# A change to a kernel

A Trainium2 kernel in Tile for eight cores. Each change is traced through the code before it is run; then its result is given, and at the end why.

## The inputs

From the reference program:

~~~python
D_MODEL = 1024
BATCH = 1
SEQ = 1024
DEPTH = 1
D_HEAD = 64
H_SB = 8
H_DSA = 8
H_IDX = 8
D_IDX = 32
SB_W = H_SB * D_HEAD
DSA_W = H_DSA * D_HEAD
IDX_QW = H_IDX * D_IDX
IN_COLS = 3 * SB_W + 3 * DSA_W + IDX_QW + D_IDX + H_IDX + 2 * D_MODEL
D_FF = 4 * D_MODEL
N_META = 16
BLOCK_Q = 128
K_SEL_MAX = 256
ROPE_THETA = 500000.0
RMS_EPS = 1e-6
kernel_name = "hybrid_stickbreak_dsa_gated"
_drawn_inputs = setup_float32
def setup_float32(seed: int = 0) -> dict:
    key = jax.random.key(0)
    ks = jax.random.split(key, 16)
    nrm = lambda k, shape, scale: jax.random.normal(k, shape, jnp.float32) * scale
    return {
        "x": nrm(ks[0], (BATCH, SEQ, D_MODEL), 1.0),
        "meta_tokens": nrm(ks[1], (N_META, D_MODEL), 1.0),
        "w_in": nrm(ks[2], (DEPTH, D_MODEL, IN_COLS), D_MODEL ** -0.5),
        "b_gate": nrm(ks[3], (DEPTH, 2 * D_MODEL), 0.1),
        "w_branch_sb": nrm(ks[4], (DEPTH, SB_W, D_MODEL), SB_W ** -0.5),
        "w_branch_dsa": nrm(ks[5], (DEPTH, DSA_W, D_MODEL), DSA_W ** -0.5),
        "w_out": nrm(ks[6], (DEPTH, D_MODEL, D_MODEL), D_MODEL ** -0.5),
        "g_mix_pre": 1.0 + nrm(ks[7], (DEPTH, D_MODEL), 0.02),
        "g_mix_post": 1.0 + nrm(ks[8], (DEPTH, D_MODEL), 0.02),
        "w_mlp_in": nrm(ks[9], (DEPTH, D_MODEL, D_FF), D_MODEL ** -0.5),
        "w_mlp_out": nrm(ks[10], (DEPTH, D_FF, D_MODEL), D_FF ** -0.5),
        "g_mlp_pre": 1.0 + nrm(ks[11], (DEPTH, D_MODEL), 0.02),
        "g_mlp_post": 1.0 + nrm(ks[12], (DEPTH, D_MODEL), 0.02),
    }
def setup_float32(seed=0):
    import zlib
    import numpy as np
    out = dict(_drawn_inputs(seed))
    spreads = {}
    factors = {'g_mix_post': 30.502, 'g_mlp_pre': 38.498, 'g_mlp_post': 63.238}
    for name, (base, spread) in spreads.items():
        noise = np.random.default_rng([zlib.crc32(name.encode()), seed]).standard_normal(out[name].shape)
        drawn = base * np.exp(spread * noise) if base else spread * noise
        out[name] = __import__('jax').numpy.asarray(drawn.astype(out[name].dtype))
    for name, factor in factors.items():
        out[name] = (out[name] * factor).astype(out[name].dtype)
    return out
def setup_inputs():
    return {k: jnp.asarray(v).astype(jnp.bfloat16) for k, v in setup_float32(0).items()}
~~~

## The kernel

This version passes the check below. Parts that the changes do not touch are left out, as marked.

~~~python
import contextlib
import numpy as np
import ml_dtypes
import concourse.bass as bass
import concourse.tile as tile
from concourse import mybir
from concourse.libnrt import PhysicalAddress, get_dma_mask_from_physical, logical_to_physical_core_id
BF = mybir.dt.bfloat16
F32 = mybir.dt.float32
AF = mybir.ActivationFunctionType
OP = mybir.AluOpType
AX = mybir.AxisListType
GROUPS = [list(range(8))]
T = 1040
NB = 9
NEG = -1e30
NIT = 13
def input_shard_spec():
    return {"x": (None, ("core_a", "core_b", "hbm"), None)}
def _tables():
    inv16 = 500000.0 ** (-np.arange(8) * (2.0 / 16))
    inv8 = 500000.0 ** (-np.arange(4) * (2.0 / 8))
# ... lines 23 to 25 left out
    def put(dst, pos, inv, at):
        h = len(inv)
        a = pos[:, None] * inv[None, :]
        dst[: len(pos), at:at + h] = np.cos(a)
        dst[: len(pos), at + h:at + 2 * h] = -np.sin(a)
        dst[: len(pos), at + 2 * h:at + 3 * h] = np.sin(a)
# ... lines 32 to 42 left out
    kt[0] = np.tile(np.cos(ang), (2, 1))
# ... lines 44 to 47 left out
def kernel(tc, ins, outs):
    nc = tc.nc
    V, S, P, G, SY = nc.vector, nc.scalar, nc.tensor, nc.gpsimd, nc.sync
# ... lines 51 to 53 left out
    with es:
        sb = es.enter_context(tc.sbuf_pool(name="sb", bufs=1))
        wk = es.enter_context(tc.sbuf_pool(name="wk", bufs=2))
        e1cm = tc.sbuf_pool(name="e1", bufs=1)
        e1 = e1cm.__enter__()
# ... lines 59 to 63 left out
        def bank(shape=(128, 512), dt=F32):
            return p1.tile(list(shape), dt, name="bank")
        def big(shape=(128, 2, 512), dt=F32):
            return p2.tile(list(shape), dt, name="big")
        def acc2():
            return p3.tile([128, 2, 512], F32, name="acc2")
        def flat(pz):
            return pz[:].rearrange("p a b -> p (a b)")
        win = ins["w_in"][0]
        x = ins["x"][0]
        def wcols(a, n):
            return win[:, a:a + n].rearrange("(k p) c -> p k c", p=128)
        xo = sb.tile([128, 1024], BF, name="xo")
        SY.dma_start(xo[:], x)
        gbc = e1.tile([128, 1024], BF, name="gbc")
        SY.dma_start(gbc[:], ins["g_mix_pre"][0:1, :].broadcast_to([128, 1024]))
        bc = sb.tile([128, 384], BF, name="bc")
        SY.dma_start(bc[:], tb["bc"][:, :])
        ident, ntri, cmask = bc[:, 0:128], bc[:, 128:256], bc[:, 256:384]
        xm = e1.tile([16, 1024], BF, name="xm")
        wix = e1.tile([128, 8, 296], BF, name="wix")
# ... lines 85 to 87 left out
        ft = sb.tile([128, 80], F32, name="ft")
        SY.dma_start(ft[:], tb["ft"][bass.ds(pid, 1)].rearrange("o p s -> (o p) s"))
        cb = e1.tile([128, T], BF, name="cb")
        SY.dma_start(cb[:], tb["cb"][bass.ds(pid, 1)].rearrange("o p s -> (o p) s"))
        wh = e1.tile([128, 8, 336], BF, name="wh")
        def wdyn(seg):
            return win[:, bass.ds(pid * 64 + seg * 512, 64)].rearrange("(k p) c -> p k c", p=128)
        def whload(j):
            SY.dma_start(wh[:, :, 64 * j:64 * j + 64], wdyn((4, 2, 5, 0, 1)[j]))
        whload(0)
        whload(1)
        def ring(f, src):
            return sb.tile([128, 4096], BF, name="wst", bufs=5)
        def hold(ap, dep):
            G.tensor_copy(ap[0:1, 0:1], dep)
        def rcols(a, dep=None):
            t = ring(None, None)
            if dep is not None:
                hold(t, dep)
            t = t[:].rearrange("p (k c) -> p k c", c=512)
            SY.dma_start(t, wcols(a, 512))
            return t
        def rrows(wname, r0, pool=None):
            if pool is None:
                t = ring(None, None)
            else:
                t = pool.tile([128, 4096], BF, name="wsu", bufs=5)
            t = t[:].rearrange("p (k c) -> p k c", c=1024)
            SY.dma_start(t, ins[wname][0][r0:r0 + 512, :].rearrange("(k p) c -> p k c", p=128))
            return t
        mhalf = sb.tile([128, 1], F32, name="mhalf")
        G.memset(mhalf[:], -0.5)
        ones = sb.tile([128, 128], BF, name="ones")
        G.memset(ones[:], -1.0)
        qz = e1.tile([128, 8, 128], BF, name="qz")
        G.memset(qz[:], 0.0)
        vds = sb.tile([128, NB, 65], BF, name="vds")
        kall = sb.tile([128, 8, T], BF, name="kall")
        qdT = sb.tile([128, 8, 128], BF, name="qdT")
        junk = sb.tile([128, T], BF, name="junk")
        ENG = {mybir.EngineType.PE, mybir.EngineType.Activation, mybir.EngineType.DVE}
        hTo = sb.tile([128, 8, 128], BF, name="hTo")
        hTx = e1.tile([128, 8, 128], BF, name="hTx")
        hTm = e1.tile([128, 8, 16], BF, name="hTm")
        kro = e1.tile([128, 4, 32], BF, name="kro")
        kxo = e1.tile([128, 128], BF, name="kxo")
        qk = e1.tile([128, 8, 32], BF, name="qk")
        wixv = e1.tile([128, 8], F32, name="wixv")
        krm = e1.tile([16, 4, 32], BF, name="krm")
        kxm = e1.tile([128, 16], BF, name="kxm")
        rt = e1.tile([128, 8, 16], F32, name="rt")
        ssq = wk.tile([128, 2], F32, name="ssq")
        ssm = wk.tile([16, 2], F32, name="ssm")
        r = wk.tile([128, 1], F32, name="rsr", bufs=4)
        rm = wk.tile([128, 1], F32, name="rsr", bufs=4)
        xg0 = wk.tile([128, 1024], BF, name="xg0", tag="xn", bufs=3)
        h = wk.tile([128, 1024], BF, name="h", tag="xn", bufs=3)
        hm2 = wk.tile([128, 1024], BF, name="hm2", tag="xn", bufs=3)
        def rope(dst, ps, np_, heads, hd, half, at, rs=None):
            t1 = wk.tile([128, 9, 2, 8], F32, name="rp1")
            t2 = wk.tile([128, 9, 2, 8], F32, name="rp2")
# ... lines 149 to 151 left out
            def tab(o):
                return ft[:np_, at + o * half:at + (o + 1) * half].unsqueeze(1).broadcast_to([np_, heads, half])
            def mul(o, i0, t):
                if rs is None:
                    V.tensor_tensor(o, i0, t, OP.mult)
                else:
                    V.scalar_tensor_tensor(o, i0, rs, t, OP.mult, OP.mult)
# ... lines 159 to 166 left out
        def trh(src, j, np_=128):
            ps = bank([128, 4, 128], BF)
            for k in range(4):
                P.transpose(ps[:, k, :np_], src[:np_, 512 * j + 128 * k:512 * j + 128 * k + 128], ident[:np_, :np_])
            return ps
        pix = big()[:, 0, :]
        def pixm(k0, k1):
            for k in range(k0, k1):
                P.matmul(pix[:, 0:256], hTx[:, k, :], wix[:, k, 0:256], start=(k == 0), stop=False, skip_group_check=True)
                P.matmul(pix[:, 256:264], hTx[:, k, :], wix[:, k, 288:296], start=False, stop=(k == 7), skip_group_check=True)
        warm = e1.tile([128, 512], BF, name="warm", tag="qsT")
        with tc.manual_schedule(engines=ENG | {mybir.EngineType.Pool}):
# ... lines 179 to 218 left out
            for _ in range(5):
                P.matmul(pw_[:, 0, :], warm[:, 0:128], warm[:], start=True, stop=True)
            qzv = qz[:].rearrange("p (b a) q -> p a b q", a=4)
            for a in range(4):
                (S.copy if a < 2 else V.tensor_copy)(qzv[32 * a:32 * a + 32, a], pk[32 * a:32 * a + 32, :, :])
        kxa = e1.tile([128, 8, 128], BF, name="kxa")
        with tc.collective(replica_groups=GROUPS, shared_outs=[kxa[:]], sems=1, stream="kx") as cc:
            n1 = cc.remote_dma_broadcast_einops(kxa[:], kxo[:], remote_sem=cc.sems[0], repeat="R p f -> S p R f")
            cc.wait_inc(cc.sems[0], n1, acquire=[kxa[:]])
        hT = [e1.tile([128, 8, 4, 128], BF, name=f"hT{j}") for j in range(2)]
        for j in range(2):
            with tc.collective(replica_groups=GROUPS, shared_outs=[hT[j][:]], sems=1, stream=f"ht{j}") as cc:
                n1 = cc.remote_dma_broadcast_einops(hT[j][:].rearrange("p r k i -> p r (k i)"),
                                                    hTo[:, 4 * j:4 * j + 4].rearrange("p k i -> p (k i)"),
                                                    remote_sem=cc.sems[0], repeat="R p f -> S p R f")
                cc.wait_inc(cc.sems[0], n1, acquire=[hT[j][:]])
        for a in (320, 328):
            hold(wh[:, 0, a:a + 1], kxo[0:1, 0:1])
        wkk = e1.tile([128, 8, 80], BF, name="wkk")
# ... lines 238 to 241 left out
        d64 = wk.tile([128, 1], BF, name="d64")
        hold(d64, hTo[0:1, 4, 0:1])
        G.memset(d64[:], 0.0)
        dep = d64[64:65, 0:1]
        G.tensor_copy(vds[64:65, 0, 0:1], dep)
        G.memset(vds[:], 1.0)
        G.tensor_copy(qdT[64:65, 0, 0:1], dep)
        G.memset(qdT[64:128], 0.0)
        kt = e1.tile([80, T], F32, name="kt")
# ... lines 251 to 254 left out
        wg = [rcols(3368 + 512 * j, hTo[0:1, 4, 0:1]) for j in range(4)]
        bg = sb.tile([4, 512], BF, name="bg")
# ... lines 257 to 259 left out
        for nm in ("g_mix_post", "g_mlp_pre", "g_mlp_post"):
            t = sb.tile([128, 1024], BF, name="b" + nm)
# ... lines 262 to 269 left out
        CH = [(0, 16, 0), (16, 512, 0), (528, 512, 1)]
        def hmov(k, c):
            c0, w, j = c
            if w == 16:
                return hTm[:, k, :]
            return hT[k // 4][:, 4 * j:4 * j + 4, k % 4, :]
        G.tensor_copy(wkk[:, :, 0:64], wh[:, :, 0:64])
        G.tensor_copy(wkk[:, :, 64:80], wh[:, :, 320:336])
        kT = sb.tile([64, T], BF, name="kT")
        vT = e1.tile([128, T], BF, name="vT")
        acc = sb.tile([128, T], F32, name="acc")
        pzs, rls = {}, {}
        def sc(h):
            pzs[h] = acc2() if h % 3 == 2 else big()
            for j in range(2):
                P.matmul(pzs[h][:, j, :], qz[:, h, :], kxa[:, 4 * j:4 * j + 4, :], start=True,
                         stop=True)
        def rlu(h):
            rls[h] = wk.tile([128, 1024], F32, name="rl")
            S.activation(rls[h][:], flat(pzs[h]), AF.Relu)
        def ac(h):
            V.scalar_tensor_tensor(acc[:, 16:T], rls[h][:], wixv[:, h:h + 1], cb[:, 16:T] if h == 0 else acc[:, 16:T],
                                   OP.mult, OP.add)
        kps = {}
        def kmm(i, k0, k1):
            c0, w, _ = CH[i]
            if k0 == 0:
                kps[i] = bank()
            for k in range(k0, k1):
                P.matmul(kps[i][:80, :w], wkk[:, k, :], hmov(k, CH[i]), start=(k == 0), stop=(k == 7))
        def kev(i):
            c0, w, _ = CH[i]
            ps = kps[i]
            ra = wk.tile([80, 512], F32, name="ra")
            rb = wk.tile([16, 512], F32, name="rb")
            S.copy(ra[:, :w], ps[:80, :w])
            S.copy(kT[:, c0:c0 + w], ps[0:64, :w])
            G.tensor_tensor(rb[:, :w], ra[64:80, :w], kt[64:80, c0:c0 + w], OP.mult)
            G.tensor_tensor(ra[0:16, :w], ra[0:16, :w], kt[0:16, c0:c0 + w], OP.mult)
            G.tensor_tensor(kT[0:16, c0:c0 + w], ra[0:16, :w], rb[:, :w], OP.add)
        with tc.manual_schedule(engines=ENG):
            S.copy(hTm[:], psm[:])
            sc(0)
            sc(1)
            rlu(0)
# ... lines 315 to 321 left out
            sc(2)
            pkm = bank([128, 16], BF)
            P.transpose(pkm[:], krm[:].rearrange("p a d -> p (a d)"), ident[:16, :16])
            S.copy(kxm[:], pkm[:])
            pst = bank([128, 8, 16])
            for h in range(8):
                P.matmul(pst[:, h, :], qz[:, h, :], kxm[:], start=True, stop=True, skip_group_check=True)
            V.scalar_tensor_tensor(rt[:], pst[:], 0.0, wixv[:].unsqueeze(2).broadcast_to([128, 8, 16]), OP.max, OP.mult)
            V.tensor_reduce(acc[:, 0:16], rt[:].rearrange("p h m -> p m h"), AX.X, OP.add)
            rlu(2)
            ac(1)
            sc(3)
# ... lines 334 to 342 left out
            sc(5)
# ... lines 344 to 351 left out
            sc(7)
# ... lines 353 to 358 left out
        mx = sb.tile([128, 4], F32, name="mx")
        steps = sb.tile([128, NIT + 2], F32, name="steps")
        cnt = sb.tile([128, 1], F32, name="cnt")
        u = sb.tile([128, 1], F32, name="u")
# ... lines 363 to 367 left out
        base = wk.tile([128, 1], F32, name="base")
        V.tensor_tensor(base[:], steps[:, 0:1], mx[:, 1:2], OP.subtract)
        e = wk.tile([128, 1], F32, name="e")
        G.memset(e[:], 0.0)
        ge = junk
        for k in range(NIT):
            V.scalar_tensor_tensor(ge[:], acc[:], e[:], base[:].broadcast_to([128, T]), OP.subtract, OP.is_ge,
                                   accum_out=cnt[:])
            nb = wk.tile([128, 1], F32, name="base")
            V.scalar_tensor_tensor(nb[:], base[:], e[:], steps[:, k + 1:k + 2], OP.add, OP.subtract)
            base = nb
            e = wk.tile([128, 1], F32, name="e")
# ... lines 380 to 384 left out
        g1 = sb.tile([128, T], BF, name="g1")
        gm = sb.tile([128, T], BF, name="gm")
        M = sb.tile([128, T], BF, name="M")
# ... lines 388 to 401 left out
        qr = e1.tile([128, 8, 64], BF, name="qr")
        prs = e1.tile([128, 8, 2, 8], F32, name="prs")
        qt = [e1.tile([128, 8, 2, 8], F32, name=f"qt{j}") for j in range(2)]
        ksT = e1.tile([128, T], BF, name="ksT")
        L8 = e1.tile([128, 1024], BF, name="L8")
        at8 = e1.tile([128, 1024], BF, name="at8")
        G.tensor_copy(ksT[64:65, 0:1], dep)
        G.memset(ksT[64:128], 0.0)
# ... lines 410 to 412 left out
        vsb = e1.tile([128, NB, 2, 64], BF, name="vsb")
# ... lines 414 to 424 left out
        vall = sb.tile([128, 8, NB * 65], BF, name="vall")
        with tc.collective(replica_groups=GROUPS, shared_outs=[kall[0:64], vall[:]], sems=1, stream="kv") as cc:
            n1 = cc.remote_dma_broadcast_einops(kall[0:64], kT[:], remote_sem=cc.sems[0], repeat="R p f -> S p R f")
            n2 = cc.remote_dma_broadcast_einops(vall[:], vds[:].rearrange("p b c -> p (b c)"), remote_sem=cc.sems[0],
                                                repeat="R p f -> S p R f")
            cc.wait_inc(cc.sems[0], n1 + n2, acquire=[kall[0:64], vall[:]])
        pq = bank()
        for k in range(8):
            P.matmul(pq[:], hTo[:, k, :], wqd[:, k, :], start=(k == 0), stop=(k == 7))
# ... lines 434 to 440 left out
        pt = bank([128, 4, 128], BF)
# ... lines 442 to 446 left out
        G.tensor_copy(kall[64:65, :, 0:1], qr[64:65, 0, 0:1].unsqueeze(1).broadcast_to([1, 8, 1]))
        for r in range(8):
            G.memset(kall[64:128, r, :], 1.0)
        tg = sb.tile([128, 2048], BF, name="tg")
        gps = {}
        def gmm(j, k0, k1):
            if k0 == 0:
                gps[j] = bank()
            for k in range(k0, min(k1, 8)):
                P.matmul(gps[j][:], hTo[:, k, :], wg[j][:, k, :], start=(k == 0), stop=False)
            if k1 == 9:
                P.matmul(gps[j][:], ident[0:4, j:j + 1].broadcast_to([4, 128]), bg[:], start=False, stop=True)
        def gev(j, bias=None):
            S.activation(tg[:, 512 * j:512 * j + 512], gps[j][:], AF.Tanh, scale=0.5, bias=zb[:] if bias is None else bias)
        gmm(0, 0, 9)
        gev(0, 0.0)
        vmb = sb.tile([128, 2, 4, 65], BF, name="vmb")
# ... lines 464 to 466 left out
        qsT = e1.tile([128, 1024], BF, name="qsT")
        for c in CH:
# ... lines 469 to 472 left out
            if w > 16:
                S.copy(qsT[:, c0 - 16:c0 - 16 + w], ps[:, :w])
            S.mul(ksT[0:64, c0:c0 + w], ps[64:128, :w], 0.125)
        def blk(b):
            return (128, 128 * b, 16 + 128 * b) if b < 8 else (128, 0, 0)
        order = list(range(7, -1, -1)) + [8]
        L, Lc = [None] * NB, [None] * NB
        def halves(q0):
            for j in (1, 0):
                s0, s1 = max(q0, 512 * j), 512 * j + 512
                if s0 < s1:
                    yield j, s0, s1
        zlast = [None]
        def zmm(pz, b, last):
            n, q0, k0 = blk(b)
            for j, s0, s1 in halves(q0):
                diag = b < 8 and s0 == q0
                zi = P.matmul(pz[:n, j, s0 - 512 * j:512], ksT[:, k0:k0 + n], qsT[:, s0:s1],
                              start=True, stop=last and not diag, skip_group_check=True)
                zlast[0] = getattr(zi, "ins", zi)
                if diag:
                    P.matmul(pz[:n, j, s0 - 512 * j:s0 - 512 * j + 128], ident, cmask,
                             start=False, stop=last, skip_group_check=True)
        for i, b in enumerate(order):
# ... lines 497 to 500 left out
            L[b] = e1.tile([128, w], BF, name=f"L{b}")
            S.activation(L[b][:n], flat(pz)[:n, q0:1024], AF.Softplus)
            if b < 7:
                Lc[b] = e1.tile([128, w - 128], BF, name=f"Lc{b}")
# ... lines 505 to 512 left out
        n, q0, k0 = blk(8)
        pz = big()
# ... lines 515 to 517 left out
        zb = sb.tile([128, 1], F32, name="zb")
        S.mul(zb[:], L8[:, 0:1], 0.0)
        nmh = sb.tile([128, 8], F32, name="nmh")
        nm2 = sb.tile([128, 8], F32, name="nm2")
        nm0 = sb.tile([128, 3], F32, name="nm0")
        tt = sb.tile([128, 8, 16], F32, name="tt")
        p3cm.__exit__(None, None, None)
        p2cm.__exit__(None, None, None)
        p5 = es.enter_context(tc.psum_pool(name="p5", bufs=2, reuse_waits="tile"))
        p2cm = tc.psum_pool(name="p2b", bufs=2, reuse_waits="tile")
        p2 = p2cm.__enter__()
        osb = [p5.tile([128, 512], F32, name="od") for _ in range(2)]
        pzs, ats, zms, zh, pes, pts, pTs, st, zt, xt = {}, {}, {}, {}, {}, {}, {}, {}, {}, {}
        pst = None
        def zp(b, mid=None):
            n, q0, k0 = blk(b)
            pz = pzs[b] = big()
            nx = 0 if b == 8 else b + 1
            for j, s0, s1 in halves(q0):
                diag = b < 8 and s0 == q0
                P.matmul(pz[:n, j, s0 - 512 * j:512], ksT[:, k0:k0 + n], qsT[:, s0:s1], start=True, stop=False,
                         skip_group_check=True)
                if diag:
                    P.matmul(pz[:n, j, s0 - 512 * j:s0 - 512 * j + 128], ident, cmask, start=False, stop=False,
                             skip_group_check=True)
                if nx < 8:
                    x0 = 128 * nx
                    if x0 >= s0 and x0 < s1:
                        P.matmul(pz[:n, j, x0 - 512 * j:x0 - 512 * j + 128], ones[:, :n], L[nx][:, 0:128],
                                 start=False, stop=False, skip_group_check=True)
                    y0 = max(x0 + 128, s0)
                    if nx < 7 and y0 < s1:
                        P.matmul(pz[:n, j, y0 - 512 * j:512], ones[:, :n], Lc[nx][:, y0 - x0 - 128:s1 - x0 - 128],
                                 start=False, stop=False, skip_group_check=True)
                P.matmul(pz[:n, j, s0 - 512 * j:512], ntri[:n, :n], L[b][:n, s0 - q0:s1 - q0],
                         start=False, stop=True, skip_group_check=True)
                if mid and j == 1:
                    mid()
        def ex(b):
            n, q0, k0 = blk(b)
            at = ats[b] = at8 if b == 8 else wk.tile([128, 1024], BF, name="at", tag="xn", bufs=3)
            m = 16 if b == 8 else 128
            S.activation(at[:m, 0:1024 - q0], flat(pzs[b])[:m, q0:1024], AF.Exp)
        def ob(b):
            n, q0, k0 = blk(b)
            for j, s0, s1 in halves(q0):
                P.matmul(osb[j][:, s0 - 512 * j:512], vsb[:n, b].rearrange("p a d -> p (a d)"), ats[b][:n, s0 - q0:s1 - q0],
                         start=(b == 7 and j == 1) or (b == 3 and j == 0), stop=(b == 8), skip_group_check=True)
        def zmt(h):
            if h % 3 < 2:
                return wk.tile([128, 1024], F32, name="rl")
            return sb.tile([128, T], F32, name="zm2", tag="acc")[:, 0:1024]
        def zmat(h):
            zt[h] = big()
            for j in range(2):
                P.matmul(zt[h][:, j, :], qdT[:, h, :], kall[:, h, 16 + 512 * j:528 + 512 * j], start=True, stop=True)
        def zmax(h):
            zms[h] = zmt(h)
            V.tensor_tensor_reduce(zms[h][:, 0:1024], flat(zt[h]), M[:, 16:T], -1.0, nm2[:, h:h + 1], OP.add, OP.min, nmh[:, h:h + 1])
        def tr(h):
            pts[h] = bank([128, 8, 128], BF)
            for b in range(8):
                P.transpose(pts[h][:, b, :], pes[h][:, 128 * b:128 * b + 128], ident)
        def evict_a(h):
            pTs[h] = lt.tile([128, 8, 128], BF, name="pT", bufs=2)
            S.copy(pTs[h][:, 0:4], pts[h][:, 0:4])
        def evict_v(h):
            V.tensor_copy(pTs[h][:, 4:8], pts[h][:, 4:8])
        def evict(h):
            pTs[h] = lt.tile([128, 8, 128], BF, name="pT", bufs=2)
            V.tensor_copy(pTs[h][:], pts[h][:])
        def zhalf(h, j):
            zh[h, j] = bank()
            P.matmul(zh[h, j][:], qdT[:, h, :], kall[:, h, 16 + 512 * j:528 + 512 * j], start=True, stop=True)
        def zhmax(h, j):
            if j == 0:
                zms[h] = zmt(h)
            V.tensor_tensor_reduce(zms[h][:, 512 * j:512 * j + 512], zh[h, j][:], M[:, 16 + 512 * j:528 + 512 * j], -1.0,
                                   nm2[:, h:h + 1] if j == 0 else nm0[:, h:h + 1], OP.add, OP.min,
                                   nm0[:, h:h + 1] if j == 0 else nmh[:, h:h + 1])
        def zexp(h):
            if h % 4 < 2:
                pes[h] = sb.tile([128, T], BF, name="pe", tag=("gm", "g1")[h % 4])
            else:
                pes[h] = lt.tile([128, 1024], BF, name="pe", bufs=2)
            S.activation(pes[h][:, 0:1024], zms[h][:, 0:1024], AF.Exp, bias=nmh[:, h:h + 1], scale=-1.0)
        with tc.manual_schedule(engines=ENG):
            gmm(1, 0, 9)
            gev(1)
            gmm(2, 0, 9)
            gev(2)
# ... lines 609 to 612 left out
            gmm(3, 0, 4)
# ... lines 614 to 616 left out
            gmm(3, 4, 9)
# ... lines 618 to 620 left out
            gev(3)
# ... lines 622 to 626 left out
            for h in range(8):
                P.matmul(pst[:, h, 0:16], qdT[:, h, :], kall[:, h, 0:16], start=True, stop=True, skip_group_check=True)
# ... lines 629 to 631 left out
            zhalf(0, 0)
            zhmax(0, 0)
# ... lines 634 to 636 left out
            zhalf(0, 1)
            zhmax(0, 1)
            zp(1, lambda: (zhalf(1, 0), zhmax(1, 0)))
            ex(1)
            zexp(0)
            ob(2)
            zhalf(1, 1)
            zhmax(1, 1)
            zp(0, lambda: (zhalf(2, 0), zhmax(2, 0)))
            ex(0)
            zexp(1)
            ob(1)
            zhalf(2, 1)
# ... lines 650 to 661 left out
            w1 = {f: lt.tile([128, 4096], BF, name="wsu", bufs=5)[:].rearrange("p (k c) -> p k c", c=512) for f in range(1, 6)}
# ... lines 663 to 665 left out
            osend = wk.tile([128, 8, 128], BF, name="osend", tag="xn", bufs=3)
            for j in range(2):
                S.copy(osend[:, 4 * j:4 * j + 4].rearrange("p s i -> p (s i)"), osb[j][:])
        def w1load(f):
            SY.dma_start(w1[f], ins["w_mlp_in"][0][:, 512 * f:512 * f + 512].rearrange("(k p) c -> p k c", p=128))
        def w1cols(f):
            w1[f] = ring(None, None)[:].rearrange("p (k c) -> p k c", c=512)
            w1load(f)
# ... lines 674 to 677 left out
        def fp(nm):
            return lt.tile([128, 1024], F32, name=nm, tag="f4", bufs=3)
        def b2(nm):
            return lt.tile([128, 1024], BF, name=nm, tag="b2", bufs=3)
        ods = [p5.tile([128, 512], F32, name="od") for _ in range(2)]
        odn = lt.tile([128, 8, 64], BF, name="odn")
        rc = lt.tile([128, 2, 4], F32, name="rc")
        odv = [t[:, 0:260].rearrange("p (h c) -> p h c", c=65) for t in ods]
        odT = lt.tile([128, 4, 128], BF, name="odT")
        m1 = b2("m1")
        def av(h):
            for b in range(8):
                P.matmul(ods[h // 4][:, 65 * (h % 4):65 * (h % 4) + 65], pTs[h][:, b, :], vall[:, h, 65 * b:65 * b + 65],
                         start=(h % 4 == 0 and b == 0), stop=False, skip_group_check=True)
        def fin0():
            V.tensor_tensor(tt[:], tt[:], nmh[:].unsqueeze(2).broadcast_to([128, 8, 16]), OP.add)
            st[0] = lt.tile([128, 8, 16], BF, name="pm")
            S.activation(st[0][:], tt[:], AF.Exp)
        def fin1():
            ptm = p4.tile([128, 128], BF, name="half")
            P.transpose(ptm[:], st[0][:].rearrange("p h m -> p (h m)"), ident)
            st[1] = lt.tile([128, 128], BF, name="pmT")
            S.copy(st[1][:], ptm[:])
        def fin2(a):
            hs = slice(4 * a, 4 * a + 4)
            P.matmul(ods[a][:, 0:260], st[1][:], vmb[:, a].rearrange("p h c -> p (h c)"), start=False, stop=True,
                     skip_group_check=True)
            V.reciprocal(rc[:, a], odv[a][:, :, 64])
            V.tensor_tensor(odn[:, hs, :], odv[a][:, :, 0:64], rc[:, a, :].unsqueeze(2).broadcast_to([128, 4, 64]), OP.mult)
        def fin3(a):
            ps = bank([128, 2, 128], BF)
            for t in range(2):
                P.transpose(ps[:, t, :], odn[:, 4 * a + 2 * t:4 * a + 2 * t + 2, :].rearrange("p h d -> p (h d)"), ident)
            S.copy(odT[:, 2 * a:2 * a + 2], ps[:])
        def xmm(a, j, ts):
            for t in ts:
                P.matmul(xt[a][j][:], (os2, odT)[a][:, t, :], (wbs, wbd)[a][:, t, 512 * j:512 * j + 512], start=(t == 0),
                         stop=(t == 3))
        gpm = wk.tile([128, 1024], BF, name="gpm", tag="ra")
        hold(gpm, nm2[0:1, 0:1])
        G.tensor_tensor(gpm[:], gpo[:], gmb[:], OP.mult)
        osT = sb.tile([128, 8, 128], BF, name="osT")
        with tc.collective(replica_groups=GROUPS, shared_outs=[osT[:]], sems=1, stream="os") as cc:
            n1 = cc.remote_dma_broadcast_einops(osT[:], osend[:], remote_sem=cc.sems[0], rearrange="R p S i -> S p R i")
            for f in range(3, 6):
                hold(w1[f][:, 0, :], osend[0:1, 0, 0:1])
            cc.wait_inc(cc.sems[0], n1, acquire=[osT[:]])
        os2 = sb.tile([128, 4, 128], BF, name="os2")
        ov = osT[:].rearrange("p (t e) i -> p e t i", e=2)
# ... lines 727 to 731 left out
        with tc.manual_schedule(engines=ENG):
# ... lines 733 to 756 left out
            xt[0] = [p4.tile([128, 512], F32, name="half") for _ in range(2)]
            xt[1] = [p4.tile([128, 512], F32, name="half") for _ in range(2)]
# ... lines 759 to 777 left out
            mTp = [p4.tile([128, 512], F32, name="half") for _ in range(2)]
            def mtr(j, src, last):
                for k in range(4):
                    P.matmul(mTp[j][:, 128 * k:128 * k + 128], src[:, 512 * j + 128 * k:512 * j + 128 * k + 128], ident,
                             start=(not last and k == 0), stop=last, skip_group_check=True)
# ... lines 783 to 790 left out
        CS = [(0, 512), (512, 896), (896, 1024)]
        def tri():
            return [p4.tile([128, 512], F32, name="half") for _ in range(3)]
        w2 = [rrows("w_mlp_out", 512 * f, lt if f >= 3 else None) for f in range(8)]
        ssq = wk.tile([128, 4], F32, name="ssq4")
        xg = b2("xg")
        G.tensor_tensor(xg[:], xo[:], gmb[:], OP.mult)
        mT = lt.tile([128, 8, 128], BF, name="mT", tag="pT", bufs=2)
        tx, v, h2 = fp("tx"), fp("v"), fp("h2")
        mm_ = wk.tile([128, 1], F32, name="rsm")
        r = wk.tile([128, 1], F32, name="rsr", bufs=4)
        hn = b2("hn")
        sq = lt.tile([128, 2], F32, name="sq")
        px = tri()
        def pxm(j, kk):
            a, b = CS[j]
            for k in range(4 * kk, 4 * kk + 4):
                P.matmul(px[j][:, 0:b - a], mT[:, k, :], wo[kk][:, k - 4 * kk, a:b], start=(k == 0), stop=(k == 7))
        def trn(src, k0, k1):
            ps = bank([128, 4, 128], BF)
            for k in range(k0, k1):
                P.transpose(ps[:, k - k0, :], src[:, 128 * k:128 * k + 128], ident)
            return ps[:, 0:k1 - k0, :]
        def stat(j):
            a, b = CS[j]
            S.activation(junk[:, a:b], px[j][:, 0:b - a], AF.Square, scale=1.0 / 32, accum_out=ssq[:, j:j + 1])
        def vtx(dst, g, j):
            a, b = CS[j]
            V.tensor_tensor(dst[:, a:b], px[j][:, 0:b - a], g[:, a:b], OP.mult)
        hnT = lt.tile([128, 8, 128], BF, name="hnT", tag="pT", bufs=2)
        ps0 = None
        KQ = [(0, 2), (2, 4), (4, 8)]
        def mlp0(k0, k1):
            for f in range(4):
                for k in range(k0, k1):
                    P.matmul(ps0[:, 128 * f:128 * f + 128], w1[0][:, k, 128 * f:128 * f + 128], hnT[:, k, :],
                             start=(k == 0 and f == 0), stop=(k == 7), skip_group_check=True)
# ... lines 828 to 865 left out
        uT = lt.tile([128, 32, 128], BF, name="uT")
        for f4 in range(8):
# ... lines 868 to 872 left out
            rl = wk.tile([128, 512], BF, name="rlu", bufs=2)
# ... lines 874 to 876 left out
        ssq = wk.tile([128, 3], F32, name="ssq3")
        tx = fp("tx2")
        def down(f4_, j):
            a, b = CS[j]
            for f in range(4):
                P.matmul(pf[j][:, 0:b - a], uT[:, 4 * f4_ + f, :], w2[f4_][:, f, a:b],
                         start=(f4_ == 0 and f == 0), stop=(f4_ == 7 and f == 3))
        m = wk.tile([128, 1], F32, name="rsm")
        r = wk.tile([128, 1], F32, name="rsr", bufs=4)
        c0 = wk.tile([128, 1], F32, name="c0")
        c1 = wk.tile([128, 1], F32, name="c1")
        ov = out[0].rearrange("(c i) d -> i c d", c=8)
        ots, oalls = [], []
        ott = [lt.tile([128, 512], BF, name=f"ot{j}", tag=("odn", "odT")[j]) for j in range(2)]
# ... lines 891 to 893 left out
        with tc.manual_schedule(engines=ENG):
# ... lines 895 to 906 left out
            for j in range(4):
                sl = slice(256 * j, 256 * j + 256)
                ots.append(ott[j // 2][:, 256 * (j % 2):256 * (j % 2) + 256])
                oalls.append(kall[:, :, sl])
                V.scalar_tensor_tensor(ots[j], tx[:, sl], r[:], h2[:, sl], OP.mult, OP.add)
        with tc.collective(replica_groups=GROUPS, shared_outs=oalls, sems=4, stream="o") as cc:
            for arm in tc.SwitchCoreId([mybir.EngineType.Pool], n=256):
# ... lines 914 to 921 left out
                if rank == 0:
                    for j in range(4):
                        cc.wait_inc(cc.sems[j], 64, acquire=[oalls[j]])
        for j in range(4):
            SY.dma_start(ov[:, :, 256 * j:256 * j + 256], oalls[j])
~~~

## The check

Each version is built for the chip and then run in the instruction-level simulator with its race detector on. The run must end, and the outputs must be finite and agree with the reference within bounds. A version can fail by a data race, a semaphore race, a deadlock, NaN or inf, wrong values, a read of memory that it has not written, or a refusal by the build. The simulator fills memory that was never written with NaN and refuses most reads of bytes that still belong to an earlier tile. Tile gives a tile its slot at its first write; tiles of one tag take their slots in the order in which the code first writes them, while other ready work may be reordered; a deadlock over slots is found when the kernel is built. The race detector takes semaphore waits and drains, with what follows from them, as order. Queue order serves between TensorE's matmuls and transposes, except in the row-tile case below; on another engine it does not order a compute instruction's write after an earlier compute instruction's read, whatever the distance. It also counts as data races, when nothing orders them, two engines on one PSUM bank and 32-partition quadrant, reads included; two matmuls from different row tiles of one tiling mode into one bank and quadrant; and two Pool instructions in which different Q7 cores both read or both write the same 16 partitions, the cores being counted from each operand's start partition. A wait on an engine's compute instruction covers its earlier compute instructions. Most reads of SBUF or PSUM bytes last written under another tensor's name are refused, padding included.

## Change 1, to the kernel above

~~~diff
--- before.py
+++ after.py
@@ -119,10 +119,9 @@
         G.memset(mhalf[:], -0.5)
         ones = sb.tile([128, 128], BF, name="ones")
         G.memset(ones[:], -1.0)
-        qz = e1.tile([128, 8, 128], BF, name="qz")
-        G.memset(qz[:], 0.0)
+        qz = e1.tile([128, 2, 128], BF, name="qz")
         vds = sb.tile([128, NB, 65], BF, name="vds")
-        kall = sb.tile([128, 8, T], BF, name="kall")
+        kall = sb.tile([128, 8, 528], BF, name="kall")
         qdT = sb.tile([128, 8, 128], BF, name="qdT")
         junk = sb.tile([128, T], BF, name="junk")
         ENG = {mybir.EngineType.PE, mybir.EngineType.Activation, mybir.EngineType.DVE}
@@ -218,9 +217,7 @@
                 P.transpose(psm[:, k, :], hm2[:16, 128 * k:128 * k + 128], ident[:16, :16])
             for _ in range(5):
                 P.matmul(pw_[:, 0, :], warm[:, 0:128], warm[:], start=True, stop=True)
-            qzv = qz[:].rearrange("p (b a) q -> p a b q", a=4)
-            for a in range(4):
-                (S.copy if a < 2 else V.tensor_copy)(qzv[32 * a:32 * a + 32, a], pk[32 * a:32 * a + 32, :, :])
+            S.copy(qz[:], pk[:])
         kxa = e1.tile([128, 8, 128], BF, name="kxa")
         with tc.collective(replica_groups=GROUPS, shared_outs=[kxa[:]], sems=1, stream="kx") as cc:
             n1 = cc.remote_dma_broadcast_einops(kxa[:], kxo[:], remote_sem=cc.sems[0], repeat="R p f -> S p R f")
@@ -245,8 +242,6 @@
         dep = d64[64:65, 0:1]
         G.tensor_copy(vds[64:65, 0, 0:1], dep)
         G.memset(vds[:], 1.0)
-        G.tensor_copy(qdT[64:65, 0, 0:1], dep)
-        G.memset(qdT[64:128], 0.0)
         kt = e1.tile([80, T], F32, name="kt")
         for j in range(2):
             hold(kt[64 * j:64 * j + 1], hTo[0:1, 4, 0:1])
@@ -275,15 +270,18 @@
             return hT[k // 4][:, 4 * j:4 * j + 4, k % 4, :]
         G.tensor_copy(wkk[:, :, 0:64], wh[:, :, 0:64])
         G.tensor_copy(wkk[:, :, 64:80], wh[:, :, 320:336])
-        kT = sb.tile([64, T], BF, name="kT")
+        kT = sb.tile([128, 528], BF, name="kT")
+        G.memset(kT[64:128, 0:16], 0.0)
         vT = e1.tile([128, T], BF, name="vT")
         acc = sb.tile([128, T], F32, name="acc")
         pzs, rls = {}, {}
         def sc(h):
-            pzs[h] = acc2() if h % 3 == 2 else big()
+            for i in (h, h + 1):
+                pzs[i] = acc2() if i % 3 == 2 else big()
             for j in range(2):
-                P.matmul(pzs[h][:, j, :], qz[:, h, :], kxa[:, 4 * j:4 * j + 4, :], start=True,
-                         stop=True)
+                for i in (h, h + 1):
+                    g = slice(32 * (i % 4), 32 * (i % 4) + 32)
+                    P.matmul(pzs[i][:, j, :], qz[g, i // 4, :], kxa[g, 4 * j:4 * j + 4, :], start=True, stop=True)
         def rlu(h):
             rls[h] = wk.tile([128, 1024], F32, name="rl")
             S.activation(rls[h][:], flat(pzs[h]), AF.Relu)
@@ -303,14 +301,14 @@
             ra = wk.tile([80, 512], F32, name="ra")
             rb = wk.tile([16, 512], F32, name="rb")
             S.copy(ra[:, :w], ps[:80, :w])
-            S.copy(kT[:, c0:c0 + w], ps[0:64, :w])
+            o, d0 = (64, c0 - 512) if i == 2 else (0, c0)
+            S.copy(kT[o:o + 64, d0:d0 + w], ps[0:64, :w])
             G.tensor_tensor(rb[:, :w], ra[64:80, :w], kt[64:80, c0:c0 + w], OP.mult)
             G.tensor_tensor(ra[0:16, :w], ra[0:16, :w], kt[0:16, c0:c0 + w], OP.mult)
-            G.tensor_tensor(kT[0:16, c0:c0 + w], ra[0:16, :w], rb[:, :w], OP.add)
+            G.tensor_tensor(kT[o:o + 16, d0:d0 + w], ra[0:16, :w], rb[:, :w], OP.add)
         with tc.manual_schedule(engines=ENG):
             S.copy(hTm[:], psm[:])
             sc(0)
-            sc(1)
             rlu(0)
             pim = bank()
             for k in range(8):
@@ -319,18 +317,18 @@
             V.tensor_copy(krm[:, 1:4], krm[:, 0:1].broadcast_to([16, 3, 32]))
             rlu(1)
             ac(0)
-            sc(2)
             pkm = bank([128, 16], BF)
             P.transpose(pkm[:], krm[:].rearrange("p a d -> p (a d)"), ident[:16, :16])
             S.copy(kxm[:], pkm[:])
             pst = bank([128, 8, 16])
             for h in range(8):
-                P.matmul(pst[:, h, :], qz[:, h, :], kxm[:], start=True, stop=True, skip_group_check=True)
+                g = slice(32 * (h % 4), 32 * (h % 4) + 32)
+                P.matmul(pst[:, h, :], qz[g, h // 4, :], kxm[g], start=True, stop=True, skip_group_check=True)
+            sc(2)
             V.scalar_tensor_tensor(rt[:], pst[:], 0.0, wixv[:].unsqueeze(2).broadcast_to([128, 8, 16]), OP.max, OP.mult)
             V.tensor_reduce(acc[:, 0:16], rt[:].rearrange("p h m -> p m h"), AX.X, OP.add)
             rlu(2)
             ac(1)
-            sc(3)
             rlu(3)
             ac(2)
             ac(3)
@@ -340,7 +338,6 @@
             rlu(4)
             ac(4)
             kmm(1, 4, 6)
-            sc(5)
             kev(0)
             rlu(5)
             ac(5)
@@ -349,7 +346,6 @@
             rlu(6)
             ac(6)
             kmm(2, 0, 4)
-            sc(7)
             kev(1)
             rlu(7)
             ac(7)
@@ -405,8 +401,6 @@
         ksT = e1.tile([128, T], BF, name="ksT")
         L8 = e1.tile([128, 1024], BF, name="L8")
         at8 = e1.tile([128, 1024], BF, name="at8")
-        G.tensor_copy(ksT[64:65, 0:1], dep)
-        G.memset(ksT[64:128], 0.0)
         for t in (L8, at8):
             hold(t, d64[0:1, 0:1])
             G.memset(t[:], 0.0)
@@ -423,11 +417,11 @@
             S.copy(vsb[:n, b0:b0 + nb], ps[:n, :nb, 0:64].unsqueeze(2).broadcast_to([n, nb, 2, 64]))
             S.copy(vds[:n, b0:b0 + nb, 0:64], ps[:n, :nb, 64:128])
         vall = sb.tile([128, 8, NB * 65], BF, name="vall")
-        with tc.collective(replica_groups=GROUPS, shared_outs=[kall[0:64], vall[:]], sems=1, stream="kv") as cc:
-            n1 = cc.remote_dma_broadcast_einops(kall[0:64], kT[:], remote_sem=cc.sems[0], repeat="R p f -> S p R f")
+        with tc.collective(replica_groups=GROUPS, shared_outs=[kall[:], vall[:]], sems=1, stream="kv") as cc:
+            n1 = cc.remote_dma_broadcast_einops(kall[:], kT[:], remote_sem=cc.sems[0], repeat="R p f -> S p R f")
             n2 = cc.remote_dma_broadcast_einops(vall[:], vds[:].rearrange("p b c -> p (b c)"), remote_sem=cc.sems[0],
                                                 repeat="R p f -> S p R f")
-            cc.wait_inc(cc.sems[0], n1 + n2, acquire=[kall[0:64], vall[:]])
+            cc.wait_inc(cc.sems[0], n1 + n2, acquire=[kall[:], vall[:]])
         pq = bank()
         for k in range(8):
             P.matmul(pq[:], hTo[:, k, :], wqd[:, k, :], start=(k == 0), stop=(k == 7))
@@ -438,27 +432,26 @@
             G.tensor_tensor(qt[1][:, :, j], prs[:, :, 1 - j],
                             ft[:, 20 + 8 * j:28 + 8 * j].unsqueeze(1).broadcast_to([128, 8, 8]), OP.mult)
         G.tensor_tensor(qr[:, :, 0:16].rearrange("p h (a d) -> p h a d", a=2), qt[0][:], qt[1][:], OP.add)
+        tg = sb.tile([128, 2048], BF, name="tg")
+        gps = {}
+        def gmm(j, k0, k1):
+            if k0 == 0:
+                gps[j] = p5.tile([128, 512], F32, name="od") if j == 3 else bank()
+            for k in range(k0, min(k1, 8)):
+                P.matmul(gps[j][:], hTo[:, k, :], wg[j][:, k, :], start=(k == 0), stop=False)
+            if k1 == 9:
+                P.matmul(gps[j][:], ident[0:4, j:j + 1].broadcast_to([4, 128]), bg[:], start=False, stop=True)
+        def gev(j, bias=None):
+            S.activation(tg[:, 512 * j:512 * j + 512], gps[j][:], AF.Tanh, scale=0.5, bias=zb[:] if bias is None else bias)
+        gmm(0, 0, 8)
         pt = bank([128, 4, 128], BF)
         for t in range(4):
             P.transpose(pt[:, t, :], qr[:, 2 * t:2 * t + 2, :].rearrange("p a d -> p (a d)"), ident)
         qv = qdT[0:64].rearrange("p (t e) q -> p e t q", e=2)
         S.mul(qv[:, 0], pt[0:64], 0.125)
         S.mul(qv[:, 1], pt[64:128], 0.125)
-        G.tensor_copy(kall[64:65, :, 0:1], qr[64:65, 0, 0:1].unsqueeze(1).broadcast_to([1, 8, 1]))
-        for r in range(8):
-            G.memset(kall[64:128, r, :], 1.0)
-        tg = sb.tile([128, 2048], BF, name="tg")
-        gps = {}
-        def gmm(j, k0, k1):
-            if k0 == 0:
-                gps[j] = bank()
-            for k in range(k0, min(k1, 8)):
-                P.matmul(gps[j][:], hTo[:, k, :], wg[j][:, k, :], start=(k == 0), stop=False)
-            if k1 == 9:
-                P.matmul(gps[j][:], ident[0:4, j:j + 1].broadcast_to([4, 128]), bg[:], start=False, stop=True)
-        def gev(j, bias=None):
-            S.activation(tg[:, 512 * j:512 * j + 512], gps[j][:], AF.Tanh, scale=0.5, bias=zb[:] if bias is None else bias)
-        gmm(0, 0, 9)
+        G.tensor_copy(qdT[64:128], qdT[0:64])
+        gmm(0, 8, 9)
         gev(0, 0.0)
         vmb = sb.tile([128, 2, 4, 65], BF, name="vmb")
         G.memset(vmb[:], 0.0)
@@ -471,8 +464,12 @@
             for k in range(8):
                 P.matmul(ps[:, :w], wh[:, k, 192:320], hmov(k, c), start=(k == 0), stop=(k == 7))
             if w > 16:
-                S.copy(qsT[:, c0 - 16:c0 - 16 + w], ps[:, :w])
+                S.copy(qsT[0:64, c0 - 16:c0 - 16 + w], ps[0:64, :w])
             S.mul(ksT[0:64, c0:c0 + w], ps[64:128, :w], 0.125)
+            if c0 < 528:
+                if w > 16:
+                    S.copy(qsT[64:128, c0 - 16:c0 - 16 + w], ps[0:64, :w])
+                S.mul(ksT[64:128, c0:c0 + w], ps[64:128, :w], 0.125)
         def blk(b):
             return (128, 128 * b, 16 + 128 * b) if b < 8 else (128, 0, 0)
         order = list(range(7, -1, -1)) + [8]
@@ -486,13 +483,13 @@
         def zmm(pz, b, last):
             n, q0, k0 = blk(b)
             for j, s0, s1 in halves(q0):
-                diag = b < 8 and s0 == q0
-                zi = P.matmul(pz[:n, j, s0 - 512 * j:512], ksT[:, k0:k0 + n], qsT[:, s0:s1],
-                              start=True, stop=last and not diag, skip_group_check=True)
-                zlast[0] = getattr(zi, "ins", zi)
-                if diag:
-                    P.matmul(pz[:n, j, s0 - 512 * j:s0 - 512 * j + 128], ident, cmask,
-                             start=False, stop=last, skip_group_check=True)
+                g = slice(64 - 64 * j, 128 - 64 * j)
+                P.matmul(pz[:n, j, s0 - 512 * j:512], ksT[g, k0:k0 + n], qsT[g, s0:s1],
+                         start=True, stop=last and not (b < 8 and s0 == q0), skip_group_check=True)
+            if b < 8:
+                j, s0 = q0 // 512, q0
+                P.matmul(pz[:n, j, s0 - 512 * j:s0 - 512 * j + 128], ident, cmask,
+                         start=False, stop=last, skip_group_check=True)
         for i, b in enumerate(order):
             n, q0, k0 = blk(b)
             w = 1024 - q0
@@ -526,20 +523,14 @@
         p5 = es.enter_context(tc.psum_pool(name="p5", bufs=2, reuse_waits="tile"))
         p2cm = tc.psum_pool(name="p2b", bufs=2, reuse_waits="tile")
         p2 = p2cm.__enter__()
-        osb = [p5.tile([128, 512], F32, name="od") for _ in range(2)]
         pzs, ats, zms, zh, pes, pts, pTs, st, zt, xt = {}, {}, {}, {}, {}, {}, {}, {}, {}, {}
         pst = None
         def zp(b, mid=None):
             n, q0, k0 = blk(b)
             pz = pzs[b] = big()
             nx = 0 if b == 8 else b + 1
+            zmm(pz, b, False)
             for j, s0, s1 in halves(q0):
-                diag = b < 8 and s0 == q0
-                P.matmul(pz[:n, j, s0 - 512 * j:512], ksT[:, k0:k0 + n], qsT[:, s0:s1], start=True, stop=False,
-                         skip_group_check=True)
-                if diag:
-                    P.matmul(pz[:n, j, s0 - 512 * j:s0 - 512 * j + 128], ident, cmask, start=False, stop=False,
-                             skip_group_check=True)
                 if nx < 8:
                     x0 = 128 * nx
                     if x0 >= s0 and x0 < s1:
@@ -570,7 +561,8 @@
         def zmat(h):
             zt[h] = big()
             for j in range(2):
-                P.matmul(zt[h][:, j, :], qdT[:, h, :], kall[:, h, 16 + 512 * j:528 + 512 * j], start=True, stop=True)
+                g = slice(64 * j, 64 * j + 64)
+                P.matmul(zt[h][:, j, :], qdT[g, h, :], kall[g, h, 16:528], start=True, stop=True)
         def zmax(h):
             zms[h] = zmt(h)
             V.tensor_tensor_reduce(zms[h][:, 0:1024], flat(zt[h]), M[:, 16:T], -1.0, nm2[:, h:h + 1], OP.add, OP.min, nmh[:, h:h + 1])
@@ -586,9 +578,12 @@
         def evict(h):
             pTs[h] = lt.tile([128, 8, 128], BF, name="pT", bufs=2)
             V.tensor_copy(pTs[h][:], pts[h][:])
-        def zhalf(h, j):
-            zh[h, j] = bank()
-            P.matmul(zh[h, j][:], qdT[:, h, :], kall[:, h, 16 + 512 * j:528 + 512 * j], start=True, stop=True)
+        def zhalf(h):
+            for j in range(2):
+                zh[h, j] = bank()
+            for j in range(2):
+                g = slice(64 * j, 64 * j + 64)
+                P.matmul(zh[h, j][:], qdT[g, h, :], kall[g, h, 16:528], start=True, stop=True)
         def zhmax(h, j):
             if j == 0:
                 zms[h] = zmt(h)
@@ -603,50 +598,52 @@
             S.activation(pes[h][:, 0:1024], zms[h][:, 0:1024], AF.Exp, bias=nmh[:, h:h + 1], scale=-1.0)
         with tc.manual_schedule(engines=ENG):
             gmm(1, 0, 9)
-            gev(1)
             gmm(2, 0, 9)
-            gev(2)
+            osb = [None, p5.tile([128, 512], F32, name="od")]
+            gmm(3, 0, 9)
             zp(7)
             ex(7)
             zp(6)
             ex(6)
-            gmm(3, 0, 4)
+            gev(3)
+            osb[0] = p5.tile([128, 512], F32, name="od")
             ob(7)
             zp(5)
             ex(5)
-            gmm(3, 4, 9)
+            gev(1)
             ob(6)
             zp(4)
             ex(4)
-            gev(3)
+            gev(2)
             ob(5)
             zp(3)
             ex(3)
             ob(4)
             pst = bank([128, 8, 64])
             for h in range(8):
-                P.matmul(pst[:, h, 0:16], qdT[:, h, :], kall[:, h, 0:16], start=True, stop=True, skip_group_check=True)
+                P.matmul(pst[:, h, 0:16], qdT[0:64, h, :], kall[0:64, h, 0:16], start=True, stop=True, skip_group_check=True)
             V.tensor_tensor(tt[:], pst[:, :, 0:16], M[:, 0:16].unsqueeze(1).broadcast_to([128, 8, 16]), OP.add)
             V.tensor_reduce(nm2[:], tt[:], AX.X, OP.max)
             V.tensor_scalar(nm2[:], nm2[:], -1.0, None, OP.mult)
-            zhalf(0, 0)
-            zhmax(0, 0)
             zp(2)
             ex(2)
             ob(3)
-            zhalf(0, 1)
+            zp(1)
+            ex(1)
+            ob(2)
+            zhalf(0)
+            zhmax(0, 0)
             zhmax(0, 1)
-            zp(1, lambda: (zhalf(1, 0), zhmax(1, 0)))
-            ex(1)
+            zp(0)
+            ex(0)
             zexp(0)
-            ob(2)
-            zhalf(1, 1)
+            ob(1)
+            zhalf(1)
+            zhmax(1, 0)
             zhmax(1, 1)
-            zp(0, lambda: (zhalf(2, 0), zhmax(2, 0)))
-            ex(0)
             zexp(1)
-            ob(1)
-            zhalf(2, 1)
+            zhalf(2)
+            zhmax(2, 0)
             zhmax(2, 1)
             zmat(3)
             zmax(3)
@@ -788,7 +785,7 @@
                 V.scalar_tensor_tensor(m2[:, sl], tg[:, 1024 + 512 * j:1536 + 512 * j], 1.0, xt[1][j][:], OP.add, OP.mult)
         for f in (6, 7):
             w1cols(f)
-        CS = [(0, 512), (512, 896), (896, 1024)]
+        CS = [(0, 512), (512, 832), (832, 1024)]
         def tri():
             return [p4.tile([128, 512], F32, name="half") for _ in range(3)]
         w2 = [rrows("w_mlp_out", 512 * f, lt if f >= 3 else None) for f in range(8)]
@@ -907,7 +904,7 @@
             for j in range(4):
                 sl = slice(256 * j, 256 * j + 256)
                 ots.append(ott[j // 2][:, 256 * (j % 2):256 * (j % 2) + 256])
-                oalls.append(kall[:, :, sl])
+                oalls.append((kall[:], vall[:])[j // 2][:, :, 256 * (j % 2):256 * (j % 2) + 256])
                 V.scalar_tensor_tensor(ots[j], tx[:, sl], r[:], h2[:, sl], OP.mult, OP.add)
         with tc.collective(replica_groups=GROUPS, shared_outs=oalls, sems=4, stream="o") as cc:
             for arm in tc.SwitchCoreId([mybir.EngineType.Pool], n=256):
~~~

### Trace

1. The hunks, in order.
 - `qz` shrinks from 8 slots to 2 and loses its zero memset. `kall` shrinks to 528 columns.
 - `S.copy(qz[:], pk[:])` replaces four 32-partition copies.
 - The zeroing of `qdT[64:128]` and its hold go.
 - `kT` becomes [128, 528], with a memset of `kT[64:128, 0:16]`. `sc` issues two heads on 32-row slices, and `kev` sends chunk 2 to partitions 64-127.
 - The schedule calls `sc` for even heads only. The `pst` score matmuls use 32-row slices, and `sc(2)` moves behind them.
 - The `ksT` zeroing goes. The kv collective now covers all of `kall`.
 - `gmm(0)` is split around the `pt` transposes. `gps[3]` moves to tag `od`. `qdT[64:128]` is copied from the lower half.
 - `qsT`/`ksT` are duplicated for early chunks. `zmm`, `zmat` and `zhalf` use 64-row slices.
 - `osb` is allocated later, and the attention schedule is reordered.
 - `CS` gets new bounds. `oalls` spans `kall` and `vall`.

2. `qz` contents. The old view `"p (b a) q -> p a b q"` with a=4 put head 4b+a on partitions 32a to 32a+31, from `pk[32a:.., b]`. The new read `qz[g, h // 4, :]` with g starting at 32*(h%4) picks the same values: head 0 gives rows 0-31 of slot 0, head 5 gives rows 32-63 of slot 1, head 7 gives rows 96-127 of slot 1. One copy writes all 128 partitions, so the missing memset leaves no unwritten byte. `krm[:, 1:4]` repeats the 32 key dims, so each quadrant of `kxm` holds the same key. The values agree.

3. Do the paired `sc` matmuls collide? For `sc(0)`, heads 0 and 1 use row tiles 0 and 32. Their outputs are `pzs[0][:, j, :]` and `pzs[1][:, j, :]`, two separate 512-fp32 regions, each one bank. Four matmuls go to four banks. `sc(2)` puts head 2 in `acc2` and head 3 in a `big`, reusing head 0's slot only after `rlu(0)` has read it. That read waits for head 0's matmul, so the row-tile change on that slot is ordered through the Activation engine. `sc(4)` needs the slots of heads 1 and 2. The pairing itself is clean, and no printed slot cycle appears, since every needed `rlu` comes earlier.

4. The `pst` loop: `pst = bank([128, 8, 16])`, then for h in 0..7 `P.matmul(pst[:, h, :], qz[g, h // 4, :], kxm[g], ...)`. Each partition gets 8*16*4 = 512 bytes, so all eight outputs sit in one 2 KiB bank.
 - h=0: rows 0-31, columns 0-15, all 128 output partitions.
 - h=1: rows 32-63, columns 16-31, same bank, same four quadrants.
 - h=3: rows 96-127. h=4 returns to rows 0-31. h=7 is again rows 96-127.
 Is anything between h=0 and h=1? The loop holds only the matmul, with no read by another engine and no new PSUM tile, so the only order is the PE queue. The Trainium skill's PSUM page says different row tiles may not access the same bank at the same time, that software must synchronise them, and that measured pairs raise a collision at four or more fp32 columns. Here there are 16. Disjoint columns do not help, as the unit is the bank and 32-partition quadrant.

5. Could Tile close step 4 by itself? Its tracker serializes two engines on a bank. Two TensorE instructions get queue order only, which falls short exactly across row tiles; the remedy given is a separate PSUM tile per row tile, and this is one tile. Before the change each matmul contracted all 128 partitions of a zero-padded `qz`, so there was a single row tile and queue order sufficed. The stated check counts this pair as a data race. The later `V.scalar_tensor_tensor(rt[:], pst[:], ...)` waits only after the whole loop.

6. The 64-row uses. `zmm` puts j=1 on rows 0-63 and j=0 on rows 64-127, and the halves are different banks of `pz`. The following `ident`/`cmask` matmul contracts 128 rows, another tiling mode. `zmat` and `zhalf` likewise give each half its own bank. The second `pst` loop uses only `qdT[0:64]` with `kall[0:64]`, one row tile. The pattern of step 4 does not repeat there.

7. Unwritten bytes. Block 3, half 0 reads `ksT[64:128, 400:528]`; the `c0 < 528` branch writes columns 0-527. `qsT[64:128]` is written for 0-511, and half 0 needs no more. `kT`: chunk 1 fills 16:528 below, chunk 2 has d0 = 528-512 = 16 and fills 16:528 above, and the memset fills the upper 0:16. All of `kT` is written before the broadcast. `G.tensor_copy(qdT[64:128], qdT[0:64])` follows both `S.mul` writes, a dependency Tile tracks.

8. Slots and ends. `od` has two buffers: `gps[3]` is written first, then `osb[1]` at `ob(7)`, and `osb[0]` first at `ob(3)`, after `gev(3)` has freed a slot. `gps[1]` and `gps[2]` hold two banks until `gev(2)`, with no printed `bank()` between. `CS` covers 512+320+192 = 1024. `oalls` needs 512 columns of `kall` (528) and of `vall` (585). No read of `zlast` is printed, so nothing is concluded from it.

9. Weighing. Space shrinks, operand starts are 0, 32, 64 and 96, and values line up. The one firm fault is the `pst` loop: consecutive matmuls from row tiles 0, 32, 64, 96 into one bank and all quadrants with only queue order between them, on every schedule. The forecast is a data race reported at those score matmuls.

Verdict before the run: it fails with a data race (chance of passing: 5 in 100).

### Result

The version failed with a data race.

~~~text
concourse.bass_interp.WorkerRaceCondition: Worker process crashed during simulation: 1 (exit code 1), 2 (exit code 1), 4 (exit code 1), 5 (exit code 1), 6 (exit code 1)
Worker 1 raised bass_rust.PsumBankConflict: PSUM bank conflict (core 0): PE WRITE(bank_382) and the earlier PE WRITE(bank_382) both use PSUM bank 1, partitions 0-31, and nothing orders them: the earlier instruction is PE instruction #154 and engine PE is only synchronized with PE instructions through #152. PSUM collision: two Tensor Engine matmuls from different row tiles (stationary operands at SBUF partitions 0 and 32, tiling mode 32x128) write the same PSUM bank quadrant (partitions 0-127 and 0-127) without ordering. The PE array runs different row tiles of one tiling mode concurrently; on  [cut]
Prior Instruction I-383 :  PE Matmult wait:S[Activation_88]>=15 out=[dt.float32@bank_382_set:[[128, 128], [1, 16]]] in=[dt.bfloat16@kxm_148_set:[[16, 32], [1, 16]], dt.bfloat16@qz_135_set:[[256, 32], [1, 128]]] start_tensor_calc=True stop_tensor_calc=True tile_size=(32, 128) tile_position=(0, 0) ldweights=False  layer=timed_kernel
Current Instruction I-384 :  PE Matmult out=[dt.float32@bank_382_set+16:[[128, 128], [1, 16]]] in=[dt.bfloat16@kxm_148_set+512:[[16, 32], [1, 16]], dt.bfloat16@qz_135_set+8192:[[256, 32], [1, 128]]] start_tensor_calc=True stop_tensor_calc=True tile_size=(32, 128) tile_position=(32, 0) ldweights=False  layer=timed_kernel
Prior Instruction Traceback:
File "kernel.py", line 326, in kernel
P.matmul(pst[:, h, :], qz[g, h // 4, :], kxm[g], start=True, stop=True, skip_group_check=True)
Current Instruction Traceback:
File "kernel.py", line 326, in tile_own_8
~~~

## Trying a fix

Step 4 found it: I-383 and I-384 are heads 0 and 1 of the `pst` loop, row tiles 0 and 32, both writing bank_382. The repair must supply one row tile for that bank; zero-padding the small `kxm` does so and leaves `qz` compact and `sc` paired.

~~~diff
--- before.py
+++ after.py
@@ -134,5 +134,6 @@
         wixv = e1.tile([128, 8], F32, name="wixv")
         krm = e1.tile([16, 4, 32], BF, name="krm")
-        kxm = e1.tile([128, 16], BF, name="kxm")
+        kxm = e1.tile([128, 4, 16], BF, name="kxm")
+        G.memset(kxm[:], 0.0)
         rt = e1.tile([128, 8, 16], F32, name="rt")
         ssq = wk.tile([128, 2], F32, name="ssq")
@@ -320,9 +321,9 @@
             pkm = bank([128, 16], BF)
             P.transpose(pkm[:], krm[:].rearrange("p a d -> p (a d)"), ident[:16, :16])
-            S.copy(kxm[:], pkm[:])
+            for a in range(4):
+                S.copy(kxm[32 * a:32 * a + 32, a, :], pkm[32 * a:32 * a + 32, :])
             pst = bank([128, 8, 16])
             for h in range(8):
-                g = slice(32 * (h % 4), 32 * (h % 4) + 32)
-                P.matmul(pst[:, h, :], qz[g, h // 4, :], kxm[g], start=True, stop=True, skip_group_check=True)
+                P.matmul(pst[:, h, :], qz[:, h // 4, :], kxm[:, h % 4, :], start=True, stop=True, skip_group_check=True)
             sc(2)
             V.scalar_tensor_tensor(rt[:], pst[:], 0.0, wixv[:].unsqueeze(2).broadcast_to([128, 8, 16]), OP.max, OP.mult)
~~~

All eight score matmuls now contract 128 rows, so queue order serves in their shared bank. Slot h % 4 of `kxm` is zero outside its 32 rows, which cancels the other three heads in `qz`. The memset covers every byte before the copies, and 96 more bytes per partition fit in the 1536 that `qz` gave up. The remaining risk is a later fault in the 64-row attention code, which the first stop hid. Chance of passing: 82 in 100.

The patched version passed the check.

The patch cures the fault: the score loop contracts 128 rows again, so queue order suffices in its bank. It gives up the 32-row slices of that loop, a small part of the change, and adds a memset and three more copies; `sc` keeps its pairs. One row tile was not the only possible repair, as "must supply" has it: a separate bank for each row tile, or a wait between row tiles, would also meet the rule. The 64-row attention code, which the forecast held open, passed with it, though not on a chip.

## Why change 1 failed

The rule that decides the case is in the message and on the PSUM page of the Trainium skill: different row tiles of one tiling mode must not access one bank and quadrant at the same time, and queue order does not serve there.

In the passing kernel the zero-padded `qz` made each matmul of the `pst` loop contract all 128 partitions, so there was one row tile.

The fault would also show on a chip: the skill reports `PSUM_COLLISION`, status 1004, measured for such writes at four or more fp32 columns; here there are 16.

The trace in hindsight. The forecast before the first run was right, and step 4 decided it. Step 5 named the protection that was lost, and the result confirms its answer: Tile added no order by itself.

Recounted, and holding: 512 bytes for `pst`; `CS` 512+320+192 = 1024; `ksT` columns 400:528 for block 3; 512 columns within 528 and 585. Step 8 is inexact in one point: `gps[1]` is last read by `gev(1)`, so only `gps[2]` holds its bank until `gev(2)`.

The patched version keeps the row slices of `sc`, `zmm`, `zmat` and `zhalf`, so steps 3 and 6 are borne out in the simulator only. Step 3's slot order and step 8's bank count partly rested on left-out lines, among them the buffer counts of the first PSUM pools; where step 3 names the slots that heads 3 and 4 reuse, it takes two buffers for `big`, which is not printed.

To carry over. When a change slices a matmul's contraction to 32 or 64 partitions, check for each run of such matmuls that outputs from different row tiles of one tiling mode do not share a PSUM bank and 32-partition quadrant, or that a wait or an explicit drain orders them; disjoint columns there do not suffice.
